# A change to a kernel

A Trainium2 kernel in raw Bass. Each change is traced through the code before it is run; then its result is given, and at the end why.

## The inputs

From the reference program:

~~~python
D_MODEL = 1024
BATCH = 1
SEQ = 1024
DEPTH = 4
DEC_BATCH = 8
DEC_SEQ = 1
PAST_LEN = 1024
PAGE_SIZE = 128
N_MIXERS = 3
N_LAYERS_A = (DEPTH + 2) // 3
N_LAYERS_B = (DEPTH + 1) // 3
N_LAYERS_C = DEPTH // 3
NORM_EPS = 1e-6
LN_EPS = 1e-5
A_EXPAND = 2
D_A = A_EXPAND * D_MODEL
CHUNK = 128
A_GROUPS = 4
HEAD_DIM = 64
N_HEADS = D_MODEL // HEAD_DIM
N_KV_HEADS = N_HEADS // 8
Q_PER_KV = N_HEADS // N_KV_HEADS
WINDOW = 128
ROPE_THETA = 10000.0
D_RNN = D_MODEL
C_BLOCKS = 4
C_BLOCK_W = D_RNN // C_BLOCKS
CONV_W = 4
LRU_C = 8.0
kernel_name = 'hybrid_gmlp_swa_rglru_decode_step'
~~~

The reference program's inputs, by name, type and shape:

~~~text
x_prompt: float32 [1, 1024, 1024]
x_sample: float32 [8, 1, 1024]
cache_b_k: float32 [1, 8, 128, 2, 64]
cache_b_v: float32 [1, 8, 128, 2, 64]
state_c_conv: float32 [1, 8, 3, 1024]
state_c_h: float32 [1, 8, 1024]
norm_pre: float32 [4, 1024]
norm_post: float32 [4, 1024]
a_w_in: float32 [2, 1024, 6144]
a_ln_g: float32 [2, 2048]
a_ln_b: float32 [2, 2048]
a_w_s: float32 [2, 4, 128, 128]
a_b_s: float32 [2, 4, 128]
a_w_out: float32 [2, 2048, 1024]
b_w_in: float32 [1, 1024, 2304]
b_sinks: float32 [1, 16]
b_w_out: float32 [1, 1024, 1024]
c_w_in: float32 [1, 1024, 2048]
c_conv_w: float32 [1, 4, 1024]
c_conv_b: float32 [1, 1024]
c_w_a: float32 [1, 4, 256, 256]
c_b_a: float32 [1, 1024]
c_w_x: float32 [1, 4, 256, 256]
c_b_x: float32 [1, 1024]
c_lam: float32 [1, 1024]
c_w_out: float32 [1, 1024, 1024]
~~~

## The kernel

This version passes the check below. Parts that the changes do not touch are left out, as marked.

~~~python
from contextlib import ExitStack
import numpy as np
import concourse.bass as bass
from concourse import mybir
F32 = mybir.dt.float32
F32R = mybir.dt.float32r
ALU = mybir.AluOpType
ACT = mybir.ActivationFunctionType
AX = mybir.AxisListType
P = 128
D = 1024
KT = D // P
# ... lines 13 to 22 left out
NBLK = T // WIN
# ... lines 24 to 46 left out
        at = self.unit, self.result, self.plain
# ... lines 48 to 53 left out
        self.sem, self.base = sem, base
    def at(self, n):
        return self.sem, n + self.base
# ... lines 57 to 75 left out
def build(nc, io):
    with ExitStack() as ctx:
# ... lines 78 to 85 left out
        def at(name, offset, shape, dtype=F32):
            size = 4
            for n in shape[1:]:
                size *= n
            assert offset + size <= END, (name, offset + size - END)
            return nc.alloc_sbuf_tensor_at(name, shape, dtype, offset=offset)
# ... lines 92 to 123 left out
        ps = ctx.enter_context(nc.psum_tensor("ps", [P, 8, 512], F32))
# ... lines 125 to 141 left out
        for i, kind in enumerate("abca"):
# ... lines 143 to 216 left out
            if kind == "b":
# ... lines 218 to 243 left out
                L.sm = at(n + "sm", o, [P, 4, 2]); o += 32
# ... lines 245 to 256 left out
                L.ss = at(n + "ss", rope_at + 2 * TILE + NS * 32 * 4, [P, 2, WIN + 1])
# ... lines 258 to 260 left out
                L.PV, L.Dy, L.Hh, L.Lo, L.zs, L.ssS, L.ssE = s("PV"), s("Dy"), s("Hh"), s("Lo"), s("zs"), s("ssS"), s("ssE")
                L.ssX, L.ssN, L.ssT, L.ssP, L.ssO, L.ssY = s("ssX"), s("ssN"), s("ssT"), s("ssP"), s("ssO"), s("ssY")
# ... lines 263 to 325 left out
        for L in layers:
# ... lines 327 to 391 left out
        STEPS = 4 * NBLK
# ... lines 393 to 403 left out
        def late_end(i):
            return [p for p in pieces_ended(step_pieces(i)) if p >= LATE]
# ... lines 406 to 416 left out
        def _(sp):
# ... lines 418 to 543 left out
            for L, prev in zip(layers, [None] + layers):
                while u < L.u1:
# ... lines 546 to 586 left out
                    if L.kind == "b" and u == L.u1 - KT + 2:
                        sp.wait_ge(*L.Hh.at(STEPS))
# ... lines 589 to 603 left out
        def _(pool):
            def normals(L):
                for i in range(STEPS):
# ... lines 607 to 621 left out
        def _(pe):
# ... lines 623 to 832 left out
                u, r = u + 3 * MA, r + A_PLAIN
                first = L.y_hi, Tiles([(L.y_lo, k) for k in range(KT)])
                pe.wait_ge(*L.comb.at(4 * A_PAIRS - 1))
                unit(ring(u), 0, u, r, *first, lambda k: L.y_low.at(k + 1))
                pe.wait_ge(*L.comb.at(4 * A_PAIRS))
                unit(ring(u + 1), 1, u + 1, r + 1, *first)
                turn(MA - 1)
                unit(ring(u + 2), 0, u + 2, r + 2, *first)
                mixing(MA - 1)
                unit(ring(u + 3), 1, u + 3, r + 3, *first)
                later_units(2, KT, u, r, *first)
                u, r = u + KT, r + KT
                second = (Tiles([(L.y_hi_x, k) if k < A_EARLY else (L.y_hi, k) for k in range(KT)]),
                          Tiles([(L.y_lo, KT + k) for k in range(KT)]))
                units(LAST, u, r, *second, lambda k: L.y_low.at(KT + k + 1))
                last_triple(L, *second)
            class Tiles:
                def __init__(self, places):
                    self.places = places
                def __getitem__(self, key):
                    a, k, c_ = key
                    t, m = self.places[k]
                    return t[a, m, c_]
            def layer_b(L):
                u, r = L.u0, L.r0
                pe.wait_ge(*L.vf_done.at(1))
                pe.wait_ge(*L.root.at(CH))
                for b in range(NBLK):
                    mm = nc.tensor.transpose(ps[:, 6 + b // 4, (b % 4) * P:(b % 4 + 1) * P],
                                             L.vf[:, b * P:(b + 1) * P], ident[:, :])
                mm.then_inc(L.v_tr.sem, 1)
                unit(ring(u + 4), 0, u + 4, r + 4, L.h_hi, L.h_lo)
                pe.wait_ge(*L.vtok_done.at(1))
                nc.tensor.transpose(ps[0:NS, 6, 0:P], L.vf[:, T:NT], ident[:, :]).then_inc(L.v_tr.sem, 1)
                unit(ring(u + 5), 1, u + 5, r + 5, L.h_hi, L.h_lo)
                def piece(p, first=0, end=KT):
                    w, ch = u + piece_unit(p), piece_part(p)
                    if ch == 0 and first == 0:
                        pe.wait_ge(w_lo_done, weighed(w))
                    if first == 0:
                        if p >= 2:
                            pe.wait_ge(*L.piece_read.at(p - 1))
                        else:
                            pe.wait_ge(evac[0], 3 * ((r + 6) // 2))
                    for k in range(first, end):
                        for t, (wt, mv) in enumerate(((w_hi, L.h_hi), (w_hi, L.h_lo), (w_lo, L.h_hi))):
                            mm = nc.tensor.matmul(ps[:, p % 2, 0:CW], wt[:, ring(w), k, :], mv[:, k, part(ch)],
                                                  start=(k == 0 and t == 0), stop=(k == KT - 1 and t == 2))
                    if end == KT:
                        mm.then_inc(result, 1)
                def scores(i):
                    qd, n = divmod(i, NBLK)
                    if n == 0:
                        pe.wait_ge(*L.rotated.at(2 * qd + 2))
                    if i == 0:
                        pe.wait_ge(*L.kset.at(1))
                        pe.wait_ge(evac[0], 3 * ((r + 6) // 2))
                        pe.wait_ge(evac[1], 3 * ((r + 6) // 2))
                    else:
                        pe.wait_ge(*L.B.at(i))
                    for t in range(2):
                        for half in range(2):
                            rows = slice(HD * half, HD * half + HD)
                            mm = nc.tensor.matmul(ps[:, 2 + half, t * 2 * WIN:(t + 1) * 2 * WIN],
                                                  L.q[rows, 2 * qd + t, n * WIN:(n + 1) * WIN],
                                                  L.kd[rows, qd // 2, n * WIN:(n + 2) * WIN], start=True, stop=True)
                    mm.then_inc(L.S.sem, 1)
                def turns(i):
                    pe.wait_ge(*L.C.at(i + 1))
                    if i:
                        pe.wait_ge(*L.PC.at(i))
                    for sb_ in range(2):
                        for h in range(4):
                            for half in range(2):
                                rows = slice(HD * half, HD * half + HD)
                                o = (4 * sb_ + h) * HD
                                mm = nc.tensor.transpose(ps[:, 4 + half, o:o + HD],
                                                         L.sc[rows, i % 2, h, sb_ * WIN:(sb_ + 1) * WIN], ident[rows, rows])
                    mm.then_inc(L.TP.sem, 1)
                def values(i):
# ... lines 913 to 920 stand in the diff
                        for half in range(2):
                            mm = nc.tensor.matmul(ps[HD * half:HD * half + HD, 6, (i % 2) * 2 * WIN:(i % 2 + 1) * 2 * WIN],
                                                  L.vtok[:, n + sb_, HD * kv:HD * kv + HD],
                                                  L.pt[:, i % 2, sb_, half * 2 * WIN:(half + 1) * 2 * WIN],
                                                  start=(sb_ == 0), stop=(sb_ == 1))
                    mm.then_inc(L.PV.sem, 1)
                def out_part(j, ch, ks):
                    w, slot = u + 18 + j, j % 2
                    for k in ks:
                        for t, (wt, mv) in enumerate(((w_hi, L.y_hi), (w_hi, L.y_lo), (w_lo, L.y_hi))):
                            mm = nc.tensor.matmul(ps[:, 3 * slot + ch, 0:CW], wt[:, ring(w), k, :], mv[:, k, ch * CW:(ch + 1) * CW],
                                                  start=(k == 0 and t == 0), stop=(k == KT - 1 and t == 2))
                    return mm
                def sample_scores():
                    pe.wait_ge(*L.zs.at(1))
                    for b in range(NS):
                        j, g = divmod(b, 4)
                        mm = nc.tensor.matmul(ps[32 * g:32 * g + 32, 7, j * (WIN + 1):(j + 1) * (WIN + 1)],
                                              L.qz[:, b, :], L.kc[:, b, :], start=True, stop=True)
                    mm.then_inc(L.ssS.sem, 1)
                def sample_turns():
                    pe.wait_ge(*L.ssN.at(1))
                    for j in range(2):
                        nc.tensor.transpose(ps[:, 7, j * P:(j + 1) * P], L.ss[:, j, 0:WIN], ident[:, :])
                    nc.tensor.matmul(ps[0:NS, 7, 2 * P:2 * P + NH], L.last[:, :], L.sel[:, 0:NH], start=True, stop=True
                                     ).then_inc(L.ssT.sem, 1)
                def sample_values():
                    pe.wait_ge(*L.ssP.at(1))
                    o = 2 * P + NH
                    nc.tensor.matmul(ps[:, 7, o:o + P], L.v8[0:NS, :], L.zo[0:NS].rearrange("p a b -> p (a b)"),
                                     start=True, stop=False)
                    for b in range(NS):
                        j, g = divmod(b, 4)
                        mm = nc.tensor.matmul(ps[:, 7, o + b * NH:o + (b + 1) * NH], L.vc[:, b, :],
                                              L.pts[:, j, 32 * g:32 * g + NH], start=False, stop=(b == NS - 1))
                    mm.then_inc(L.ssO.sem, 1)
                for i in range(2):
                    piece(i)
                    scores(i)
                for i in range(STEPS):
                    now = step_pieces(i)
                    for p, first, end in now[:1]:
                        piece(p, first, end)
                    if i == 27:
                        pe.wait_ge(w_lo_done, weighed(u + 18))
                        pe.wait_ge(*L.piece_read.at(36))
                        pe.wait_ge(*L.Lo.at(19))
                        out_part(0, 0, range(0, 3))
                    if i == 28:
                        out_part(0, 0, range(3, 6))
                    if i == 29:
                        pe.wait_ge(*L.Lo.at(22))
                        out_part(0, 1, range(0, 3))
                    if i == 30:
                        out_part(0, 1, range(3, 6))
                    if i == STEPS - 1:
                        pe.wait_ge(w_lo_done, weighed(u + 19))
                        pe.wait_ge(*L.B.at(STEPS))
                        out_part(1, 0, range(0, 6))
                    if i:
                        values(i - 1)
                    for p, first, end in now[1:]:
# ... lines 983 to 991 stand in the diff
                        scores(i + 2)
                    turns(i)
                sample_values()
                pe.wait_ge(*L.Lo.at(30))
                out_part(0, 1, range(6, KT))
                values(STEPS - 1)
                out_part(1, 0, range(6, KT))
                pe.wait_ge(*L.PC.at(STEPS))
                out_part(1, 1, range(KT))
                pe.wait_ge(*L.Lo.at(STEPS))
                pe.wait_ge(*L.y_lo_done.at(1))
                for j in range(2):
                    out_part(j, 2, range(KT)).then_inc(result, 3)
                later_units(1, LAST, u + 18, r + 18, L.y_hi, L.y_lo)
                last_triple(L, L.y_hi, L.y_lo)
            def layer_c(L):
                u, r = L.u0, L.r0
                later_units(2, KT, u, r, L.h_hi, L.h_lo)
                def g_unit(m):
                    r_ = L.g_result(m)
                    u_ = u + KT + 3 * (m // 2) + 1 + m % 2
                    unit(ring(u_), r_ % 2, u_, r_, L.h_hi, L.h_lo)
                def gate_unit(n):
                    u_ = u + KT + 3 * n
                    first = L.gate_result(2 * n, 0)
                    pe.wait_ge(w_lo_done, weighed(u_))
                    pe.wait_ge(*L.xsplit.at(2 * n + 2))
                    for q in range(4):
                        slot = (first + q) % 2
                        pe.wait_ge(evac[slot], 3 * ((first + q) // 2))
                        for i in range(2):
                            for t, (wt, mv) in enumerate(((w_hi, L.xc_hi[:, i]), (w_hi, L.xc_lo[i]), (w_lo, L.xc_hi[:, i]))):
                                for ch in range(CH):
                                    mm = nc.tensor.matmul(ps[:, 3 * slot + ch, 0:CW], wt[:, ring(u_), 2 * q + i, :],
                                                          mv[:, ch * CW:(ch + 1) * CW],
                                                          start=(i == 0 and t == 0), stop=(i == 1 and t == 2))
                        mm.then_inc(result, 3)
                for n in range(4):
                    gate_unit(n)
                    g_unit(2 * n)
                    g_unit(2 * n + 1)
                units(LAST, u + KT + 12, r + KT + 24, L.y_hi, L.y_lo, lambda k: L.y_lo_done.at(k + 1))
                last_triple(L, L.y_hi, L.y_lo)
            pe.wait_ge(setup, 1)
            for L, prev in zip(layers, [None] + layers):
                first_pair(L, prev)
                if L.kind == "a":
                    layer_a(L)
                elif L.kind == "b":
                    layer_b(L)
                else:
                    layer_c(L)
            post(layers[-1], 2)
        @block.scalar
        def _(act):
            act.dma_start(g_pre[:], io["g_pre"]).then_inc(gains, 16)
            nc.scalar.preload_act_table_set("natural_log_exp_and_others")
            def w_high(u):
                if u < N_UNITS:
                    act.wait_ge(w_loaded[ring(u)], 16 * (ordinal[u] // W_RING + 1))
                    nc.scalar.activation(w_hi[:, ring(u)], w_raw[:, ring(u)], ACT.Copy).then_inc(w_hi_done, 1)
            def cross(prev, L):
                def out_squares(j, c):
                    slot = triple_slot(j)
                    if prev.kind == "a":
                        if j == 2:
                            act.wait_ge(result, triple_done(prev, j, c))
                            act.dma_start(x[:, 2:2 + A_EARLY, part(c)], prev.saved.rearrange("k p n -> p k n")[:, 2:2 + A_EARLY, part(c)]
                                          ).then_inc(x_own[c], 16)
                        act.wait_ge(*prev.acc_done.at(LAST + TRIPLE.index((j, c)) + 1))
                        src = prev.acc[:, LAST + j, part(c)]
                    else:
                        act.wait_ge(result, triple_done(prev, j, c))
                        src = ps[:, 3 * slot + c, 0:CW]
                    if j < 2 and (j, c) != (0, 0):
                        squares = [t for t in TRIPLE if t[0] < 2]
                        act.wait_ge(*summed(prev, *squares[squares.index((j, c)) - 1]))
                    nc.scalar.activation(rx[:, part(c)] if j == 2 else sq_own[:, :], src, ACT.Square).then_inc(prev.ysq_done.sem, 1)
                    gain = g_post[:, prev.i, LAST + j:LAST + j + 1]
                    if prev.kind == "a":
# ... lines 1072 to 1074 left out
                def inverse_root(c, sums, signal, copies=1):
                    nc.scalar.activation(rx[:, part(c)], sums, ACT.Ln, scale=1.0 / (copies * D), bias=eps[:, 0:1])
                    nc.scalar.drain()
                    nc.scalar.activation(rx[:, part(c)], rx[:, part(c)], ACT.Exp, scale=-0.5).then_inc(signal.sem, 1)
# ... lines 1079 to 1101 left out
                if prev is None:
# ... lines 1103 to 1110 left out
                    w_high(1)
                    tiles(0, range(4, KT))
                else:
# ... lines 1114 to 1116 left out
                    def next_weight(j):
                        if L is not None:
                            w_high(L.u0 + j)
                    w_high(prev.u1 - 1)
# ... lines 1121 to 1144 left out
                if L is not None:
# ... lines 1146 to 1149 left out
                    w_high(L.u0 + 2)
# ... lines 1151 to 1164 left out
                    w_high(L.u0 + 3)
# ... lines 1166 to 1168 left out
            def out_single(L, r):
                for m in range(LAST):
                    w_high(L.u1 - KT + m + 2)
# ... lines 1172 to 1176 left out
            def layer_a(L):
# ... lines 1178 to 1253 left out
                def inverse_deviation():
                    nc.scalar.preload_act_table_set("natural_log_exp_and_others")
                    for c in range(CH):
# ... lines 1257 to 1259 left out
                        nc.scalar.activation(L.rstd[:, part(c)], L.rstd[:, part(c)], ACT.Exp, scale=-0.5).then_inc(L.rstd_done.sem, 1)
# ... lines 1261 to 1277 left out
                w_high(L.u0 + 4)
# ... lines 1279 to 1282 left out
                w_high(L.u0 + 5)
# ... lines 1284 to 1296 left out
                for p in range(A_PAIRS):
                    m = p - V_PAIRS
                    for i in range(N_OPS):
# ... lines 1300 to 1333 left out
                        if p == A_PAIRS - 1 and i in (4, 5):
                            w_high(L.u0 + 3 * MA + i - 4)
# ... lines 1336 to 1340 left out
                def evacuate(m):
# ... lines 1342 to 1344 left out
                    w_high(L.u0 + 3 * MA + m + 2)
# ... lines 1346 to 1352 left out
                        for n in range(KT, KT + A_EARLY):
                            high_part(n)
                act.wait_ge(result, 3 * (r + KT))
                high_part(KT + A_EARLY)
                evacuate(KT - 1)
                for m in range(KT + A_EARLY + 1, MA):
                    high_part(m)
                act.dma_start(io["av"][L.j], v_new[:]).then_inc(L.vout.sem, 16)
                for m in range(LAST):
                    w_high(L.u1 - KT + m + 2)
                    act.wait_ge(*L.acc_done.at(m + 1))
                    act.wait_ge(*L.yssq_done.at(m)) if m else None
                    nc.scalar.activation(sqt[:], L.acc[:, m, :], ACT.Square).then_inc(L.ysq_done.sem, 1)
                    nc.scalar.activation(L.acc[:, m, :], L.acc[:, m, :], ACT.Copy, scale=g_post[:, L.i, m:m + 1])
                act.wait_ge(*L.vout.at(16))
            def layer_b(L):
                def swap(src):
                    for a in range(4):
                        b = a ^ 1
                        rows, other = slice(32 * a, 32 * a + 32), slice(32 * b, 32 * b + 32)
                        act.dma_start(L.sw[rows, :], src(other)).then_inc(L.sw_done.sem, 16)
                act.wait_ge(*L.in_done.at(1))
                swap(lambda rows: L.kf[rows, :])
                def q_swap(j, m):
                    act.wait_ge(*L.in_done.at(j + 1))
                    act.wait_ge(*L.rotated.at(m))
                    swap(lambda rows: L.q[rows, m, :])
                def silu(j, m):
                    act.wait_ge(*L.in_done.at(j + 1))
                    nc.scalar.activation(L.gate[:, m, :], L.gate[:, m, :], ACT.Silu).then_inc(L.act_done.sem, 1)
                def unit_end(j):
                    is_q, m = piece_tile(3 * (j - 6))
                    if not is_q and m % 2:
                        silu(j - 1, m - 1)
                        silu(j, m)
                    w_high(L.u0 + j + 2)
                w_high(L.u0 + 4)
                act.wait_ge(*L.k_rot.at(1))
                q_swap(2, 0)
                w_high(L.u0 + 5)
                for kv in range(2):
                    for half in range(2):
                        nc.scalar.activation(L.kd[64 * half:64 * half + 64, kv, P:P + NT], L.kf[64 * kv:64 * kv + 64, :], ACT.Copy)
                nc.scalar.drain().then_inc(L.kset.sem, 1)
                q_swap(3, 1)
                for m in range(2):
                    silu(4 + m, m)
                    w_high(L.u0 + 6 + m)
                def gate_tanh(p):
                    act.wait_ge(*L.piece_read.at(p + 1))
                    if p == LATE + 1:
                        act.wait_ge(*L.rotated.at(KT))
                    if p >= LATE + 2:
                        act.wait_ge(*L.gate_done.at(p - LATE - 1))
                    nc.scalar.activation(L.th[p % 2][:], L.gate[:, 6 + p % 2, part(piece_part(p))], ACT.Tanh).then_inc(L.gate_th.sem, 1)
                def exps(i):
                    p = i % 2
                    act.wait_ge(*L.B.at(i + 1))
                    for h in range(4):
                        nc.scalar.activation(L.sc[:, p, h, :], L.sc[:, p, h, :], ACT.Exp, scale=-1.0,
                                             bias=L.mx[:, p, 0, h:h + 1], accum_out=L.mx[:, p, 2, h:h + 1])
                    act.wait_ge(*L.sink_less.at(i + 1))
                    nc.scalar.activation(L.mx[:, p, 3, :], L.mx[:, p, 3, :], ACT.Exp)
                    nc.scalar.drain().then_inc(L.X.sem, 1)
                def copies(i):
                    act.wait_ge(*L.TP.at(i + 1))
                    if i >= 2:
                        act.wait_ge(*L.PV.at(i - 1))
                    nc.scalar.activation(L.pt[:, i % 2].rearrange("p s (h a n) -> p a (s h) n", a=2, n=HD),
                                         ps[:, 4:6, :].rearrange("p a (x n) -> p a x n", n=HD), ACT.Copy).then_inc(L.PC.sem, 1)
                def highs(i):
                    qd, n = divmod(i, NBLK)
                    cols = slice(n * WIN, (n + 1) * WIN)
                    act.wait_ge(*L.Dy.at(i + 1))
                    nc.scalar.activation(L.y_hi[:, 2 * qd:2 * qd + 2, cols], L.gate[:, 2 * qd:2 * qd + 2, cols], ACT.Copy
                                         ).then_inc(L.Hh.sem, 1)
                def ended(i):
                    for j in units_ended(i):
                        unit_end(j)
                    if i == 22:
# ... lines 1433 to 1438 stand in the diff
                    if i:
# ... lines 1440 to 1458 stand in the diff
                highs(STEPS - 1)
                act.wait_ge(consts, 16 * n_consts)
                nc.scalar.activation(layers[2].sp[:, 0], cvec[:, 7], ACT.Abs)
                nc.scalar.drain()
                nc.scalar.activation(layers[2].sp[:, 0], layers[2].sp[:, 0], ACT.Exp, scale=-1.0).then_inc(layers[2].sp_e.sem, 1)
                out_single(L, L.r0 + 2 * KT + 2)
            def layer_c(L):
                def y_high(m):
                    act.wait_ge(*L.y_done.at(m + 1))
                    nc.scalar.activation(L.y_hi[:, m, :], L.it[:, m % 2, :], ACT.Copy).then_inc(L.y_hi_done.sem, 1)
                def square_root(m):
                    nc.scalar.activation(L.rc[m % 2][:], L.rc[m % 2][:], ACT.Sqrt).then_inc(L.root2.sem, 1)
                def silu(m):
                    act.wait_ge(*L.in_done.at(m + 1))
                    nc.scalar.activation(L.gate[:, m, :], L.gate[:, m, :], ACT.Silu).then_inc(L.g_act.sem, 1)
                def conv_high(n):
                    act.wait_ge(*L.conv_done.at(2 * n + 2))
                    for t in range(2):
                        nc.scalar.activation(L.xc_hi[:, t, :], L.xc[:, 2 * n + t, :], ACT.Copy).then_inc(L.xh.sem, 1)
                def gate(m, q, dst, vec):
                    res = L.gate_result(m, q)
                    act.wait_ge(result, 3 * (res + 1))
                    nc.scalar.activation(chunks(dst[:, m % 2, :]), psum_result(res % 2), ACT.Sigmoid, bias=cvec[:, vec, m:m + 1])
                    nc.scalar.drain().then_inc(evac[res % 2], 3)
                for m in range(2, KT):
                    w_high(L.u0 + 2 + m)
                    if m == 4:
                        conv_high(0)
                nc.scalar.preload_act_table_set("sigmoid_and_others")
                act.wait_ge(*L.sp_done.at(1))
                def r_gate(m):
                    if m >= 2:
                        act.wait_ge(*L.used.at(m - 1))
                    gate(m, 0, L.rt, 5)
                def i_gate(m):
                    if m >= 2:
                        act.wait_ge(*L.y_lo_done.at(m - 1))
                    gate(m, 1, L.it, 6)
                    nc.scalar.drain().then_inc(L.sig.sem, 1)
                def tanh(m):
                    nc.scalar.activation(L.rc[m % 2][:], L.rt[:, m % 2, :], ACT.Tanh, scale=L.sp[:, 1, m:m + 1])
                def exp(m):
                    nc.scalar.activation(L.rt[:, m % 2, :], L.rt[:, m % 2, :], ACT.Exp, scale=L.sp[:, 2, m:m + 1])
                    nc.scalar.drain().then_inc(L.th.sem, 1)
                def multiplier(m):
                    act.wait_ge(*L.pm.at(m + 1))
                    square_root(m)
                def both(func, m):
                    func(m)
                    func(m + 1)
                for n in range(4):
                    m = 2 * n
                    if n:
                        silu(m - 1)
                    r_gate(m)
                    i_gate(m)
                    if n:
                        w_high(L.u0 + KT + 3 * n + 1)
                    r_gate(m + 1)
                    if n:
                        y_high(m - 1)
                    i_gate(m + 1)
                    w_high(L.u0 + KT + 3 * n + 2)
                    both(tanh, m)
                    both(exp, m)
                    if n < 3:
                        conv_high(n + 1)
                    both(multiplier, m)
                    w_high(L.u0 + KT + 3 * n + 3)
                    silu(m)
                    y_high(m)
                silu(KT - 1)
                y_high(KT - 1)
                w_high(L.u0 + KT + 13)
                out_single(L, L.r0 + KT + 24)
            for L, prev in zip(layers, [None] + layers):
                cross(prev, L)
                (layer_a if L.kind == "a" else layer_b if L.kind == "b" else layer_c)(L)
            cross(layers[-1], None)
        @block.vector
        def _(dve):
# ... lines 1540 to 1976 left out
            def layer_b(L):
# ... lines 1978 to 2045 left out
                def gate_silu(p):
                    dve.wait_ge(*L.gate_th.at(p - LATE + 1))
                    g = L.gate[:, 6 + p % 2, part(piece_part(p))]
                    V.scalar_tensor_tensor(g, L.th[p % 2][:], 1.0, g, ALU.add, ALU.mult).then_inc(L.gate_done.sem, 1)
                    V.drain()
# ... lines 2051 to 2059 left out
                                               L.mask[:, min(n, 1), :], -SCALE, L.minus_sink[:, 4 * qd + h:4 * qd + h + 1],
                                               ALU.add, ALU.min, L.mx[:, p, 0, h:h + 1])
                    V.drain().then_inc(L.B.sem, 1)
                    V.tensor_tensor(L.mx[:, p, 3, :], L.sink[:, 4 * qd:4 * qd + 4], L.mx[:, p, 0, :], ALU.add)
                    V.drain().then_inc(L.sink_less.sem, 1)
                def outputs(i):
                    qd, n = divmod(i, NBLK)
                    dve.wait_ge(*L.PV.at(i + 1))
                    if n == 0 and qd < 3:
                        dve.wait_ge(*L.act_done.at(2 * qd + 2))
                    g = L.gate[:, 2 * qd:2 * qd + 2, cols(n)]
                    V.tensor_tensor(g, ps[:, 6, (i % 2) * 2 * WIN:(i % 2 + 1) * 2 * WIN].rearrange("p (t n) -> p t n", t=2), g, ALU.mult
                                    ).then_inc(L.Dy.sem, 1)
                def lows(i):
                    qd, n = divmod(i, NBLK)
                    dve.wait_ge(*L.Hh.at(i + 1))
                    V.tensor_tensor(L.y_lo[:, 2 * qd:2 * qd + 2, cols(n)], L.gate[:, 2 * qd:2 * qd + 2, cols(n)],
                                    L.y_hi[:, 2 * qd:2 * qd + 2, cols(n)], ALU.subtract).then_inc(L.Lo.sem, 1)
                W1 = WIN + 1
                def sample_keys():
                    V.memset(L.qz[:], 0.0)
                    V.drain()
                    for kv in range(2):
                        for half in range(2):
                            V.tensor_copy(L.qz[HD * kv:HD * kv + HD, :, 8 * kv + half:8 * kv + 8:2],
                                          L.q[HD * half:HD * half + HD, 4 * kv:4 * kv + 4, T:NT].rearrange("p t b -> p b t"))
                    dve.wait_ge(*L.at_in.at(16 * 7))
                    for kv in range(2):
                        rows = slice(HD * kv, HD * kv + HD)
                        V.tensor_copy(L.kc[rows, :, WIN], L.kd[rows, kv, P + T:P + NT])
                    V.drain().then_inc(L.zs.sem, 1)
                def sample_maxima():
                    dve.wait_ge(*L.ssS.at(1))
                    V.tensor_scalar(L.ss[:], ps[:, 7, 0:2 * W1].rearrange("p (j n) -> p j n", j=2), SCALE, None, ALU.mult)
                    V.drain()
                    V.tensor_reduce(L.sm[:, 0], L.ss[:], AX.X, ALU.max)
                    V.drain()
                    V.tensor_tensor(L.sm[:, 0], L.sm[:, 0], L.sk[:], ALU.max)
                    V.drain()
                    V.tensor_tensor(L.ss[:], L.ss[:], L.sm[:, 0].rearrange("p (e o) -> p e o", o=1).to_broadcast([P, 2, W1]),
                                    ALU.subtract)
                    V.tensor_tensor(L.sm[:, 2], L.sk[:], L.sm[:, 0], ALU.subtract)
                    V.drain().then_inc(L.ssE.sem, 1)
                def sample_normals():
                    dve.wait_ge(*L.ssX.at(1))
                    V.tensor_reduce(L.sm[:, 1], L.ss[:], AX.X, ALU.add)
                    V.drain()
                    V.tensor_tensor(L.sm[:, 1], L.sm[:, 1], L.sm[:, 2], ALU.add)
                    V.drain()
                    V.reciprocal(L.sm[:, 3], L.sm[:, 1])
                    V.drain()
                    V.tensor_tensor(L.ss[:], L.ss[:], L.sm[:, 3].rearrange("p (e o) -> p e o", o=1).to_broadcast([P, 2, W1]),
                                    ALU.mult)
                    V.drain()
                    V.tensor_tensor(L.last[:].rearrange("p (j g) -> p j g", j=2),
                                    L.ss[:, :, WIN:W1].to_broadcast([P, 2, 4]),
                                    L.sel[:, NH:NH + 4].rearrange("p (o g) -> p o g", o=1).to_broadcast([P, 2, 4]), ALU.mult)
                    V.drain().then_inc(L.ssN.sem, 1)
                def sample_probs():
                    dve.wait_ge(*L.ssT.at(1))
                    V.tensor_copy(L.pts[:].rearrange("p j n -> p (j n)"), ps[:, 7, 0:2 * P])
                    V.tensor_tensor(L.zo[0:NS], ps[0:NS, 7, 2 * P:2 * P + NH].rearrange("p (o h) -> p o h", o=1).to_broadcast([NS, NS, NH]),
                                    L.dx[0:NS], ALU.mult)
                    V.drain().then_inc(L.ssP.sem, 1)
                def sample_outputs():
                    dve.wait_ge(*L.ssO.at(1))
                    o = 2 * P + NH
                    for kv in range(2):
                        src = ps[HD * kv:HD * kv + HD, 7, o:o + P].rearrange("p (b k t r) -> p k r t b", b=NS, k=2, t=4)
                        for half in range(2):
                            rows = slice(HD * half, HD * half + HD)
                            V.tensor_tensor(L.ys[rows, 4 * kv:4 * kv + 4, :], src[:, kv, half], L.gate[rows, 4 * kv:4 * kv + 4, T:NT],
                                            ALU.mult)
                    V.drain().then_inc(L.ssY.sem, 1)
                read_piece(0)
                dve.wait_ge(*L.at_in.at(16 * 5))
                V.tensor_scalar(L.minus_sink[:], L.sink[:], -1.0, None, ALU.mult)
                V.drain()
                maxima(0)
                to_rotate = []
# ... lines 2140 to 2145 stand in the diff
                    if i:
                        outputs(i - 1)
                    if i >= 2:
                        lows(i - 2)
                    for p in pieces_ended(now[1:]):
                        read_piece(p)
                    for j in units_ended(i - 1) if i else []:
                        w_low(L.u0 + j + 2)
                        is_q, m = piece_tile(3 * (j - 6))
                        if is_q:
                            to_rotate += [(m, ch) for ch in range(CH)]
# ... lines 2157 to 2164 stand in the diff
                        w_low(L.u0 + 19)
                    if i == 23:
# ... lines 2167 to 2175 stand in the diff
                outputs(STEPS - 1)
                dve.wait_ge(*L.ssH.at(1))
                V.tensor_tensor(L.y_lo[:, :, T:NT], L.ys[:], L.y_hi[:, :, T:NT], ALU.subtract).then_inc(L.y_lo_done.sem, 1)
                lows(STEPS - 1)
                yssq(L)
            def layer_c(L):
                r = L.r0
                for j in range(2):
                    V.memset(L.xr[j][:, 0:CONV - 1], 0.0)
                V.drain()
                dve.wait_ge(*L.c_in.at(32))
                def tap(t, m):
                    return col_of(cvec, t, m)
                def read_x(m):
                    read(L.xr[m % 2][:, CONV - 1:CONV - 1 + NT], m % 2, m + (r + 1))
                    w_low(L.u0 + 2 + m)
                def conv(m):
                    xr = L.xr[m % 2]
                    st = L.st[:, m]
                    V.tensor_copy(st[:, CONV - 1, :], xr[:, CONV - 1 + T:CONV - 1 + NT])
                    V.tensor_copy(tile_of(L.cp, m), xr[:, T:T + CONV - 1])
                    out = tile_of(L.xc, m)
                    V.tensor_scalar(out[:, 0:T], xr[:, 0:T], tap(0, m), tap(4, m), ALU.mult, ALU.add)
                    V.tensor_scalar(out[:, T:NT], st[:, 0, :], tap(0, m), tap(4, m), ALU.mult, ALU.add)
                    V.drain()
                    for t in range(1, CONV):
                        V.scalar_tensor_tensor(out[:, 0:T], xr[:, t:t + T], tap(t, m), out[:, 0:T], ALU.mult, ALU.add)
                        V.scalar_tensor_tensor(out[:, T:NT], st[:, t, :], tap(t, m), out[:, T:NT], ALU.mult, ALU.add)
                        V.drain()
                    V.drain().then_inc(L.conv_done.sem, 1)
                def decay(m):
                    rt, rc = L.rt[:, m % 2, :], L.rc[m % 2]
                    it = L.it[:, m % 2, :]
                    dve.wait_ge(*L.sig.at(m + 1))
                    V.tensor_tensor(it, it, L.xc[:, m, :], ALU.mult)
                    dve.wait_ge(*L.th.at(m + 1))
                    V.tensor_tensor(L.hs[:], rt, rt, ALU.mult)
                    V.drain()
                    V.scalar_tensor_tensor(rc[:], L.hs[:], 1.0, rc[:], ALU.add, ALU.mult)
                    V.drain().then_inc(L.pm.sem, 1)
                def recur(m):
                    rt, it, rc = L.rt[:, m % 2, :], L.it[:, m % 2, :], L.rc[m % 2]
                    dve.wait_ge(*L.root2.at(m + 1))
                    V.memset(rc[:, 0:1], 1.0)
                    V.drain()
                    V.tensor_tensor(it, it, rc[:], ALU.mult)
                    V.tensor_tensor(L.hs[:, T:NT], rt[:, T:NT], L.h0[:, m, :], ALU.mult)
                    V.drain()
                    V.tensor_tensor_scan(L.hs[:, 0:T], rt[:, 0:T], it[:, 0:T], 0.0, ALU.mult, ALU.add)
                    V.tensor_tensor(L.hs[:, T:NT], L.hs[:, T:NT], it[:, T:NT], ALU.add)
                    V.drain().then_inc(L.used.sem, 1)
                    V.tensor_copy(L.hp[:, m:m + 1], L.hs[:, T - 1:T])
                    V.tensor_copy(L.hn[:, m, :], L.hs[:, T:NT])
                def gated(m):
                    dve.wait_ge(*L.g_act.at(m + 1))
                    V.tensor_tensor(L.it[:, m % 2, :], L.hs[:], L.gate[:, m, :], ALU.mult)
                    V.drain().then_inc(L.y_done.sem, 1)
                def low(m):
                    dve.wait_ge(*L.y_hi_done.at(m + 1))
                    V.tensor_tensor(L.y_lo[:, m, :], L.it[:, m % 2, :], L.y_hi[:, m, :], ALU.subtract)
                    V.drain().then_inc(L.y_lo_done.sem, 1)
                def conv_low(n):
                    for t in range(2):
                        dve.wait_ge(*L.xh.at(2 * n + t + 1))
                        V.tensor_tensor(L.xc_lo[t][:], L.xc[:, 2 * n + t, :], L.xc_hi[:, t, :], ALU.subtract
                                        ).then_inc(L.xsplit.sem, 1)
                def read_g(m):
                    read(L.gate[:, m, :], m % 2, L.g_result(m) + 1)
                    V.drain().then_inc(L.in_done.sem, 1)
                for m in range(KT):
                    conv(m)
                    if m + 2 < KT:
                        read_x(m + 2)
                    if m == 2:
                        conv_low(0)
                for n in range(4):
                    m = 2 * n
                    if n:
                        read_g(m - 1)
                        low(m - 2)
# ... lines 2256 to 2386 left out
~~~

## The check

Each version is built for the chip and then run in the instruction-level simulator with its race detector on. The run must end, and the outputs must be finite and agree with the reference within bounds. A version can fail by a data race, a semaphore race, a deadlock, NaN or inf, wrong values, a read of memory that it has not written, or a refusal by the build. The simulator fills memory that was never written with NaN and refuses most reads of bytes that still belong to an earlier tile. The race detector takes semaphore waits and drains, with what follows from them, as order. Queue order serves between TensorE's matmuls and transposes, except in the row-tile case below; on another engine it does not order a compute instruction's write after an earlier compute instruction's read, whatever the distance. It also counts as data races, when nothing orders them, two engines on one PSUM bank and 32-partition quadrant, reads included; two matmuls from different row tiles of one tiling mode into one bank and quadrant; and two Pool instructions in which different Q7 cores both read or both write the same 16 partitions, the cores being counted from each operand's start partition. A wait on an engine's compute instruction covers its earlier compute instructions. Most reads of SBUF or PSUM bytes last written under another tensor's name are refused, padding included.

## Change 1, to the kernel above

~~~diff
--- before.py
+++ after.py
@@ -913,8 +913,8 @@
                     qd, n = divmod(i, NBLK)
                     kv = qd // 2
                     pe.wait_ge(*L.PC.at(i + 1))
-                    if i >= 2:
-                        pe.wait_ge(*L.Dy.at(i - 1))
+                    if i:
+                        pe.wait_ge(*L.Dy.at(i))
                     else:
                         pe.wait_ge(*L.vtok_done.at(2))
                     for sb_ in range(2):
@@ -983,9 +983,8 @@
                         piece(p, first, end)
                     if i == 25:
                         sample_scores()
-                    if i == 30:
+                    if i == STEPS - 1:
                         sample_turns()
-                    if i == STEPS - 1:
                         pe.wait_ge(*L.Lo.at(27))
                         out_part(0, 0, range(6, KT))
                     if i + 2 < STEPS:
@@ -1433,6 +1432,13 @@
                         w_high(L.u0 + 18)
                     for p in late_end(i):
                         gate_tanh(p)
+                    if i == 27:
+                        w_high(L.u0 + 19)
+                    if i == 28:
+                        act.wait_ge(*L.ssE.at(1))
+                        nc.scalar.activation(L.ss[:], L.ss[:], ACT.Exp)
+                        nc.scalar.activation(L.sm[:, 2], L.sm[:, 2], ACT.Exp)
+                        nc.scalar.drain().then_inc(L.ssX.sem, 1)
                 AFTER_COPIES = 17
                 exps(0)
                 for i in range(STEPS):
@@ -1440,19 +1446,14 @@
                         copies(i - 1)
                     if i > AFTER_COPIES:
                         ended(i - 1)
+                        highs(i - 2)
                     if i + 1 < STEPS:
                         exps(i + 1)
-                    if i:
+                    if 0 < i < AFTER_COPIES:
                         highs(i - 1)
                     if i < AFTER_COPIES:
                         ended(i)
-                    if i == 27:
-                        w_high(L.u0 + 19)
-                    if i == 28:
-                        act.wait_ge(*L.ssE.at(1))
-                        nc.scalar.activation(L.ss[:], L.ss[:], ACT.Exp)
-                        nc.scalar.activation(L.sm[:, 2], L.sm[:, 2], ACT.Exp)
-                        nc.scalar.drain().then_inc(L.ssX.sem, 1)
+                highs(STEPS - 2)
                 copies(STEPS - 1)
                 act.wait_ge(*L.ssY.at(1))
                 nc.scalar.activation(L.y_hi[:, :, T:NT], L.ys[:], ACT.Copy).then_inc(L.ssH.sem, 1)
@@ -2140,6 +2141,8 @@
                 for i in range(STEPS):
                     if i + 1 < STEPS:
                         maxima(i + 1)
+                    for p in late_end(i - 1) if i else ():
+                        gate_silu(p)
                     now = step_pieces(i) if i else ((1, 0, KT),) + step_pieces(0)
                     for p in pieces_ended(now[:1]):
                         read_piece(p)
@@ -2157,8 +2160,6 @@
                     for m, ch in to_rotate[:2]:
                         rotate_part(m, ch)
                     to_rotate = to_rotate[2:]
-                    for p in late_end(i - 1) if i else ():
-                        gate_silu(p)
                     if i == 24:
                         w_low(L.u0 + 18)
                     if i == 28:
@@ -2167,9 +2168,9 @@
                         sample_keys()
                     if i == 27:
                         sample_maxima()
-                    if i == 29:
+                    if i == 30:
                         sample_normals()
-                    if i == 30:
+                    if i == 31:
                         sample_probs()
                 lows(STEPS - 2)
                 sample_outputs()
~~~

### Trace

1. The hunks, in order.
 - PE `values(i)`: the wait becomes `L.Dy.at(i)` for every i ≥ 1 (PSUM bank 6).
 - PE loop: `sample_turns()` moves from trip 30 to trip 31 (bank 7, `ssN`, `ssT`).
 - ACT `ended`: gains the bodies for 27 (`w_high(u0+19)`) and 28 (`ss`, `sm`, `ssX`).
 - ACT loop: above trip 17 `highs(i-2)` runs before `exps(i+1)`; below 17 `highs(i-1)` stays; `highs(STEPS-2)` follows the loop.
 - DVE: `gate_silu(late_end(i-1))` moves to just after `maxima(i+1)`; `sample_normals` moves 29→30 and `sample_probs` 30→31.

2. Counts. The score tiles and `out_part` waits fit NBLK = 8, so STEPS = 32. `highs` runs 0..15 in trips 1..16, nothing in trip 17, 16..29 in trips 18..31, then 30, then 31 after the last copy. Each index appears once and in order, so `Hh` counts still name the right tile. `ended` runs 0..16 directly and 17..30 through i-1; indices 27 and 28 run in trips 28 and 29.

3. Does bank 6 become unsafe with later highs? Formerly `copies(i)` followed `highs(i-1)`, which waits for `Dy.at(i)`, so PC carried the order. In trip 18 now, `copies(17)` runs before `highs(16)`, and PC no longer covers `outputs(16)`. The new wait in `values(17)` is `Dy.at(17)`, exactly `outputs(16)`. For i=1 it is `Dy.at(1)`; for i=31, `Dy.at(31)`. The two engines cannot meet in bank 6, the collision that the Trainium skill's PSUM page describes per bank and quadrant.

4. Can that wait close a cycle? `values(i)` is in PE trip i+1; `outputs(i-1)` is in DVE trip i and needs `values(i-1)` from PE trip i. At i=17: PE trip 18 needs DVE trip 17, which needs PE trip 17. At i=31, `outputs(30)` needs `values(30)`, issued in PE trip 31 ahead of `sample_turns`. No cycle.

5. Does `lows(i-2)` starve? In DVE trip 20, `lows(18)` waits for `Hh.at(19)`, given by `highs(18)` in ACT trip 20. That trip first needs `TP.at(20)` from PE trip 19 and `PV.at(18)`; `highs(18)` needs `Dy.at(19)` from DVE trip 19. All are earlier. `lows(30)` needs `highs(30)`, which now precedes `copies(31)` and the `ssY` wait, so `sample_outputs` is reachable.

6. Sample chain. PE trip 25 gives `ssS`; DVE trip 27 gives `ssE`; ACT trip 29 gives `ssX`; DVE trip 30 gives `ssN`; PE trip 31 gives `ssT`; DVE trip 31 gives `ssP`; `sample_values` follows the PE loop. Before `sample_turns`, PE needs `B.at(32)` (DVE trip 30), `PC.at(31)` (ACT trip 31) and `Dy.at(30)` (DVE trip 30). `ss` and `sm` are drained at each handover. Bank 7 was read by `sample_maxima`, covered by `ssN`.

7. Output parts. `Lo.at(27)` is `lows(26)`, DVE trip 28; `Lo.at(22)` at PE trip 29 is DVE trip 23. `Lo.at(30)` is `lows(29)`, which comes in DVE trip 31 before `sample_probs`. Columns of part 1 end at 688, tile n=5, i=29, so the count suffices.

8. Could the earlier `gate_silu` wait on itself? It needs `gate_th`, from `ended(i-1)` in ACT trip i. `gate_tanh(LATE+1)` waits for `L.rotated.at(KT)`, and DVE rotates later in trip i. If piece LATE+1 ended in trip i-1 and the last rotation fell in trip i, this would hang. `scores(24)`, PE trip 22, needs `rotated.at(8)`, and `maxima(24)` opens DVE trip 23, so rotation is finished by DVE trip 22. Only an end of piece LATE+1 by trip 21 could hang. The `step_pieces` lines are left out. Six late pieces must be read by PE trip 27; one per trip from 21 to 26 would put LATE+1 at 22, its silu in trip 23. Nothing printed shows the bad case.

9. Other inputs of `gate_silu`: `piece_read` is from DVE trip i-1, and `gate_done` from earlier silus. Running it before `outputs(i-1)` makes the gate ready sooner, with a drain behind it.

10. `w_high(u0+19)` moves ahead of `exps(29)`; `w_low(u0+18)` is in DVE trip 24 and the last piece was read by PE trip 27. SP's load waits are left out; nothing shown makes that load depend on `exps(29)`.

11. Forecast: a pass. The riskiest new access is `values(i)` into bank 6 without highs' order, closed by `pe.wait_ge(*L.Dy.at(i))`. The remaining doubt is the rotation wait of step 8.

Verdict before the run: it passes the check (chance of passing: 77 in 100).

### Result

The version passed the check. It also gave the right result on a Trainium2 chip.

## Why change 1 passed

A near version failed with a data race:

~~~text
PsumBankConflict: PSUM bank conflict (core 0): PE WRITE(ps) and the earlier DVE READ(ps) both use PSUM bank 6, partitions 0-31, and nothing orders them: the earlier instruction is DVE instruction #975 and engine PE is only synchronized with DVE instructions through #974.
Prior Instruction I-24277 : DVE TensorTensor wait:S[act_done]>=22 out=[dt.float32@l1_gate_131_set+4128:[[8256, 128], [1032, 2], [1, 128]]] in=[dt.float32@ps_set+3072:[[4096, 128], [1, 256]], dt.float32@l1_gate_131_set+4128:[[8256, 128], [1032, 2], [1, 128]]] op=AluOpType.mult  update:S[Dy]++1
[cut]
~~~

From that version to this one:

~~~diff
--- before.py
+++ after.py
@@ -914,6 +914,6 @@
                     kv = qd // 2
                     pe.wait_ge(*L.PC.at(i + 1))
-                    if i >= 2:
-                        pe.wait_ge(*L.Dy.at(i - 1))
+                    if i:
+                        pe.wait_ge(*L.Dy.at(i))
                     else:
                         pe.wait_ge(*L.vtok_done.at(2))
~~~

The weak place is PSUM bank 6 once ACT's `highs` moves later. In the old loop trip i ran `highs(i - 1)`, with `act.wait_ge(*L.Dy.at(i + 1))` inside `highs`, before trip i+1 ran `copies(i)`. So `PC.at(i + 1)` carried `outputs(i - 1)` to PE, although `values(i)` itself asked only for `Dy.at(i - 1)`. After the change trip 18 runs `copies(17)` before `highs(16)`, so PC no longer carries `outputs(16)`. The new `pe.wait_ge(*L.Dy.at(i))` gives `Dy.at(17)` directly.

The near version differs only there. Its earlier access reads ps at +3072, bank 6, and writes the gate at +4128 = 4 × 1032, so qd = 2, n = 0: this is `outputs(16)`. The PE write is likely `values(17)`, which fills the other half of the bank and waited only for `Dy.at(16)`. The separate columns do not help: by the PSUM page and the message the rule is bank × 32-partition quadrant. The wait adds no cycle: `values(17)` is in PE trip 18, `outputs(16)` in DVE trip 17, and that needs `values(16)` from PE trip 17. The chip run of the passing version was right; the near version on a chip is not run.

The trace in hindsight. The forecast was right. Step 3 decided it: it named trip 18, `copies(17)`, `highs(16)` and `Dy.at(17)`, the very case in the near version's message. Step 10 is false in "moves ahead of `exps(29)`": the call went from the end of trip 27, already before `exps(29)`, to trip 28 after `copies(27)`. The recounts in steps 2, 4, 5, 6 and 7 agree with the code. Step 8's "one per trip from 21 to 26" is a guess, as `step_pieces` and `LATE` are left out. Step 10's claim on the last piece also rests on left-out lines. The pass settles both doubts for the simulator: no hang from the rotation wait or from the later weight copy.

To carry over. When a consumer such as `highs` is moved behind a copy whose semaphore another engine waits on, list which earlier reads that semaphore used to carry, and check that the engine that next uses the shared PSUM bank still has a wait that covers each of them, even where the columns are disjoint.
